# MLP phase: more seven-product quads, matmuls regrouped into high and low passes, and the ReLU-square, form and sum steps rescheduled

A Trainium2 kernel in raw Bass, reviewed for correctness before it was run.

## The reference

~~~python
import math
import jax, jax.numpy as jnp
from jax import lax
import numpy as np
D_MODEL = 2048
BATCH = 1
SEQ = 256
DEPTH = 1
ATTN_HEAD_DIM = 128
ATTN_HEADS = D_MODEL // ATTN_HEAD_DIM
ATTN_WIDTH = ATTN_HEADS * ATTN_HEAD_DIM
MOBA_BLOCK = 256
MOBA_TOPK = 3
QUERY_CHUNK = 32
SSM_EXPAND = 2
SSM_INNER = SSM_EXPAND * D_MODEL
SSM_HEAD_DIM = 64
SSM_HEADS = SSM_INNER // SSM_HEAD_DIM
SSM_GROUPS = 8
SSM_STATE = 128
SSM_CONV = 4
SSM_CHUNK = 128
SSM_CONV_DIM = SSM_INNER + 2 * SSM_GROUPS * SSM_STATE
N_BRANCHES = 2
D_FF = 4 * D_MODEL
IN_SPLITS = (ATTN_WIDTH, ATTN_WIDTH, ATTN_WIDTH, SSM_INNER, SSM_CONV_DIM, SSM_HEADS, N_BRANCHES * D_MODEL)
IN_COLS = 3 * ATTN_WIDTH + SSM_INNER + SSM_CONV_DIM + SSM_HEADS + N_BRANCHES * D_MODEL
EPS = 1e-6
NEG_INF = -1e30
kernel_name = "hybrid_moba_ssd_gated_block"
def rms_norm(x, w):
    xf = x.astype(jnp.float32)
    y = xf * lax.rsqrt(jnp.mean(jnp.square(xf), axis=-1, keepdims=True) + EPS)
    return (y * w.astype(jnp.float32)).astype(x.dtype)
def alibi_slopes(n_heads):
    return jnp.exp2(-8.0 * jnp.arange(1, n_heads + 1, dtype=jnp.float32) / n_heads)
def moba_attention(q, k, v, slopes):
    bsz, n_h, seq, dh = q.shape
    nb = -(-seq // MOBA_BLOCK)
    pad = nb * MOBA_BLOCK - seq
    kp = jnp.pad(k, ((0, 0), (0, 0), (0, pad), (0, 0)))
    vp = jnp.pad(v, ((0, 0), (0, 0), (0, pad), (0, 0)))
    k_blocks = kp.reshape(bsz, n_h, nb, MOBA_BLOCK, dh)
    v_blocks = vp.reshape(bsz, n_h, nb, MOBA_BLOCK, dh)
    k_mean = jnp.mean(k_blocks.astype(jnp.float32), axis=3)
    n_sel = max(1, min(MOBA_TOPK, nb - 1))
    scale = dh ** -0.5
    gather_blocks = jax.vmap(jax.vmap(lambda blocks, idx: blocks[idx]))
    blk_pos = jnp.arange(MOBA_BLOCK)
    def chunk_fn(c):
        q0 = c * QUERY_CHUNK
        qc = lax.dynamic_slice_in_dim(q, q0, QUERY_CHUNK, axis=2)
        t = q0 + jnp.arange(QUERY_CHUNK)
        own = q0 // MOBA_BLOCK
        gate = jnp.einsum('bhqd,bhnd->bhqn', qc.astype(jnp.float32), k_mean)
        gate = jnp.where(jnp.arange(nb) < own, gate, NEG_INF)
        _, sel = lax.top_k(gate, n_sel)
        sel_valid = sel < own
        kg = gather_blocks(k_blocks, sel)
        vg = gather_blocks(v_blocks, sel)
        s_sel = jnp.einsum('bhqd,bhqjkd->bhqjk', qc, kg).astype(jnp.float32) * scale
        pos_sel = sel[..., None] * MOBA_BLOCK + blk_pos
        dist_sel = (t[:, None, None] - pos_sel).astype(jnp.float32)
        s_sel = s_sel - slopes[:, None, None, None] * dist_sel
        s_sel = jnp.where(sel_valid[..., None], s_sel, NEG_INF)
        ko = lax.dynamic_slice_in_dim(kp, own * MOBA_BLOCK, MOBA_BLOCK, axis=2)
        vo = lax.dynamic_slice_in_dim(vp, own * MOBA_BLOCK, MOBA_BLOCK, axis=2)
        s_own = jnp.einsum('bhqd,bhkd->bhqk', qc, ko).astype(jnp.float32) * scale
        dist_own = t[:, None] - (own * MOBA_BLOCK + blk_pos)[None, :]
        s_own = jnp.where(dist_own >= 0, s_own - slopes[:, None, None] * dist_own.astype(jnp.float32), NEG_INF)
        logits = jnp.concatenate([s_sel.reshape(bsz, n_h, QUERY_CHUNK, n_sel * MOBA_BLOCK), s_own], axis=-1)
        p = jax.nn.softmax(logits, axis=-1)
        p_sel = p[..., :n_sel * MOBA_BLOCK].reshape(bsz, n_h, QUERY_CHUNK, n_sel, MOBA_BLOCK)
        p_own = p[..., n_sel * MOBA_BLOCK:]
        out = (jnp.einsum('bhqjk,bhqjkd->bhqd', p_sel, vg.astype(jnp.float32))
               + jnp.einsum('bhqk,bhkd->bhqd', p_own, vo.astype(jnp.float32)))
        return out.astype(q.dtype)
    outs = lax.map(chunk_fn, jnp.arange(seq // QUERY_CHUNK))
    return outs.transpose(1, 2, 0, 3, 4).reshape(bsz, n_h, seq, dh)
def causal_depthwise_conv(u, w, b):
    width = w.shape[0]
    out = lax.conv_general_dilated(
        u, w[:, None, :], window_strides=(1,), padding=[(width - 1, 0)],
        dimension_numbers=('NWC', 'WIO', 'NWC'), feature_group_count=u.shape[-1])
    return out + b
def ssd_chunked(x, dt, a, b_in, c_in):
    bsz, seq, n_h, p = x.shape
    g, n = b_in.shape[2], b_in.shape[3]
    hg = n_h // g
    ln = SSM_CHUNK
    nc = seq // ln
    xf = (x.astype(jnp.float32) * dt[..., None]).reshape(bsz, nc, ln, g, hg, p)
    la = (dt * a).reshape(bsz, nc, ln, g, hg)
    a_cum = jnp.cumsum(la, axis=2)
    bc = b_in.astype(jnp.float32).reshape(bsz, nc, ln, g, n)
    cc = c_in.astype(jnp.float32).reshape(bsz, nc, ln, g, n)
    seg = a_cum[:, :, :, None] - a_cum[:, :, None]
    causal = jnp.tril(jnp.ones((ln, ln), dtype=bool))[None, None, :, :, None, None]
    decay = jnp.exp(jnp.where(causal, seg, -jnp.inf))
    cb = jnp.einsum('bclgn,bcsgn->bclsg', cc, bc)
    y_diag = jnp.einsum('bclsgh,bcsghp->bclghp', cb[..., None] * decay, xf)
    decay_to_end = jnp.exp(a_cum[:, :, -1:] - a_cum)
    states = jnp.einsum('bclgn,bclghp->bcghpn', bc, xf * decay_to_end[..., None])
    chunk_decay = jnp.exp(a_cum[:, :, -1])
    def step(h, inp):
        st, dcy = inp
        return h * dcy[..., None, None] + st, h
    h0 = jnp.zeros((bsz, g, hg, p, n), jnp.float32)
    _, prev = lax.scan(step, h0, (states.swapaxes(0, 1), chunk_decay.swapaxes(0, 1)))
    prev = prev.swapaxes(0, 1)
    y_off = jnp.einsum('bclgn,bcghpn->bclghp', cc, prev) * jnp.exp(a_cum)[..., None]
    return (y_diag + y_off).reshape(bsz, seq, n_h, p)
def mamba2_branch(z, xbc, dt_raw, conv_w, conv_b, dt_bias, a_log, d_skip, norm_w):
    bsz, seq, _ = xbc.shape
    xbc = jax.nn.silu(causal_depthwise_conv(xbc, conv_w, conv_b))
    xs = xbc[..., :SSM_INNER].reshape(bsz, seq, SSM_HEADS, SSM_HEAD_DIM)
    b_in = xbc[..., SSM_INNER:SSM_INNER + SSM_GROUPS * SSM_STATE].reshape(bsz, seq, SSM_GROUPS, SSM_STATE)
    c_in = xbc[..., SSM_INNER + SSM_GROUPS * SSM_STATE:].reshape(bsz, seq, SSM_GROUPS, SSM_STATE)
    dt = jax.nn.softplus(dt_raw.astype(jnp.float32) + dt_bias.astype(jnp.float32))
    a = -jnp.exp(a_log.astype(jnp.float32))
    y = ssd_chunked(xs, dt, a, b_in, c_in) + xs.astype(jnp.float32) * d_skip.astype(jnp.float32)[:, None]
    y = y.reshape(bsz, seq, SSM_INNER) * jax.nn.silu(z.astype(jnp.float32))
    yg = y.reshape(bsz, seq, SSM_GROUPS, SSM_INNER // SSM_GROUPS)
    yg = yg * lax.rsqrt(jnp.mean(jnp.square(yg), axis=-1, keepdims=True) + EPS)
    y = yg.reshape(bsz, seq, SSM_INNER) * norm_w.astype(jnp.float32)
    return y.astype(z.dtype)
def setup_inputs(seed: int = 0) -> dict:
    key = jax.random.key(seed)
    ks = jax.random.split(key, 18)
    f32 = jnp.float32
    def normal(k, shape, scale):
        return jax.random.normal(k, shape, f32) * scale
    x = normal(ks[0], (BATCH, SEQ, D_MODEL), 1.0)
    mix_norm_w = 1.0 + normal(ks[1], (DEPTH, D_MODEL), 0.02)
    w_in = normal(ks[2], (DEPTH, D_MODEL, IN_COLS), D_MODEL ** -0.5)
    q_norm_w = 1.0 + normal(ks[3], (DEPTH, ATTN_HEAD_DIM), 0.02)
    k_norm_w = 1.0 + normal(ks[4], (DEPTH, ATTN_HEAD_DIM), 0.02)
    conv_w = normal(ks[5], (DEPTH, SSM_CONV, SSM_CONV_DIM), SSM_CONV ** -0.5)
    conv_b = normal(ks[6], (DEPTH, SSM_CONV_DIM), 0.01)
    dt0 = jnp.exp(jax.random.uniform(ks[7], (DEPTH, SSM_HEADS), f32, math.log(1e-3), math.log(1e-1)))
    dt_bias = dt0 + jnp.log(-jnp.expm1(-dt0))
    a_log = jnp.log(jax.random.uniform(ks[8], (DEPTH, SSM_HEADS), f32, 1.0, 16.0))
    d_skip = 1.0 + normal(ks[9], (DEPTH, SSM_HEADS), 0.02)
    ssm_norm_w = 1.0 + normal(ks[10], (DEPTH, SSM_INNER), 0.02)
    w_attn_out = normal(ks[11], (DEPTH, ATTN_WIDTH, D_MODEL), ATTN_WIDTH ** -0.5)
    w_ssm_out = normal(ks[12], (DEPTH, SSM_INNER, D_MODEL), SSM_INNER ** -0.5)
    w_out = normal(ks[13], (DEPTH, D_MODEL, D_MODEL), D_MODEL ** -0.5)
    mlp_norm_w = 1.0 + normal(ks[14], (DEPTH, D_MODEL), 0.02)
    w_up = normal(ks[15], (DEPTH, D_MODEL, D_FF), D_MODEL ** -0.5)
    w_down = normal(ks[16], (DEPTH, D_FF, D_MODEL), D_FF ** -0.5)
    return {"x": x, "mix_norm_w": mix_norm_w, "w_in": w_in, "q_norm_w": q_norm_w, "k_norm_w": k_norm_w,
            "conv_w": conv_w, "conv_b": conv_b, "dt_bias": dt_bias, "a_log": a_log, "d_skip": d_skip,
            "ssm_norm_w": ssm_norm_w, "w_attn_out": w_attn_out, "w_ssm_out": w_ssm_out, "w_out": w_out,
            "mlp_norm_w": mlp_norm_w, "w_up": w_up, "w_down": w_down}
def reference(x, mix_norm_w, w_in, q_norm_w, k_norm_w, conv_w, conv_b, dt_bias, a_log, d_skip,
              ssm_norm_w, w_attn_out, w_ssm_out, w_out, mlp_norm_w, w_up, w_down):
    bsz, seq, _ = x.shape
    slopes = alibi_slopes(ATTN_HEADS)
    split_points = []
    acc = 0
    for width in IN_SPLITS[:-1]:
        acc += width
        split_points.append(acc)
    h = x
    for layer in range(DEPTH):
        hn = rms_norm(h, mix_norm_w[layer])
        proj = hn @ w_in[layer]
        q, k, v, z, xbc, dt_raw, gate_logits = jnp.split(proj, split_points, axis=-1)
        q = rms_norm(q.reshape(bsz, seq, ATTN_HEADS, ATTN_HEAD_DIM), q_norm_w[layer]).transpose(0, 2, 1, 3)
        k = rms_norm(k.reshape(bsz, seq, ATTN_HEADS, ATTN_HEAD_DIM), k_norm_w[layer]).transpose(0, 2, 1, 3)
        v = v.reshape(bsz, seq, ATTN_HEADS, ATTN_HEAD_DIM).transpose(0, 2, 1, 3)
        attn = moba_attention(q, k, v, slopes).transpose(0, 2, 1, 3).reshape(bsz, seq, ATTN_WIDTH)
        y_attn = attn @ w_attn_out[layer]
        ssm = mamba2_branch(z, xbc, dt_raw, conv_w[layer], conv_b[layer], dt_bias[layer], a_log[layer],
                            d_skip[layer], ssm_norm_w[layer])
        y_ssm = ssm @ w_ssm_out[layer]
        gates = jax.nn.sigmoid(gate_logits.astype(jnp.float32)).astype(h.dtype)
        g_attn, g_ssm = gates[..., :D_MODEL], gates[..., D_MODEL:]
        h = h + (g_attn * y_attn + g_ssm * y_ssm) @ w_out[layer]
        u = rms_norm(h, mlp_norm_w[layer]) @ w_up[layer]
        h = h + jnp.square(jax.nn.relu(u)) @ w_down[layer]
    return h
_drawn_inputs = setup_inputs
def setup_inputs(seed=0):
    import zlib
    import numpy as np
    out = dict(_drawn_inputs(seed))
    spreads = {}
    factors = {'mix_norm_w': 3.267,
     'q_norm_w': 8.0,
     'k_norm_w': 8.0,
     'conv_b': 7.886,
     'd_skip': 200.0,
     'ssm_norm_w': 16.128,
     'mlp_norm_w': 10.126}
    for name, (base, spread) in spreads.items():
        noise = np.random.default_rng([zlib.crc32(name.encode()), seed]).standard_normal(out[name].shape)
        drawn = base * np.exp(spread * noise) if base else spread * noise
        out[name] = __import__('jax').numpy.asarray(drawn.astype(out[name].dtype))
    for name, factor in factors.items():
        out[name] = (out[name] * factor).astype(out[name].dtype)
    return out
~~~

## The kernel before

This version passed the check below.

Parts that the change does not touch are left out, as marked.

~~~python
import concourse.bass as bass
from concourse import mybir
from contextlib import ExitStack
D = 2048
T = 256
P = 128
NTOK = T // P
HD = 128
NH = D // HD
INNER = 2 * D
SHD = 64
SNH = INNER // SHD
GROUPS = 8
HG = SNH // GROUPS
GW = INNER // GROUPS
NST = 128
EPS = 1e-6
Q0, K0, V0 = 0, D, 2 * D
Z0 = 3 * D
XBC0 = Z0 + INNER
DT0 = XBC0 + (INNER + 2 * GROUPS * NST)
GATE0 = DT0 + SNH
COLS = 512
KT = D // P
UK = 2
US = KT // UK
SLOTS = 4
LEAD = 3
XLEAD = 2
B_QKV = 0
B_CONV = 12
B_SSD = 24
B_GATE = 40
B_SSM = 44
B_OUT = 52
B_MLP = 56
QUADS = 8
PAIRS = 16
M0 = B_MLP * US
UP_SEVEN = (0, 3, 5)
UP_SEVEN_LATE = (0, 3)
DOWN_SEVEN = (0, 3, 5)
DOWN_SEVEN_FIRST = (0,)
UP_ORDER = (0, 1, 2, 3, 4, 5, 6, 7)
UP_ORDER_LATE = (0, 1, 2, 4, 3, 5, 6, 7)
DOWN_ORDER = (0, 1, 2, 3, 4, 5, 6, 7)
DOWN_ORDER_LATE = (0, 1, 2, 3, 4, 5, 6, 7)
def seven(m):
    if m == 0:
        return ()
    return (UP_SEVEN, UP_SEVEN_LATE, DOWN_SEVEN_FIRST, DOWN_SEVEN)[m % 4]
def quads(m):
    order = (UP_ORDER, UP_ORDER_LATE, DOWN_ORDER, DOWN_ORDER_LATE)[m % 4]
    if m < PAIRS - 1:
        return [(True, s) if s in seven(m) else (False, ((s, 0), (s, 1))) for s in order]
    head = [(True, s) if s in seven(m) else (False, ((s, 0), (s, 1))) for s in order[:6]]
    return head + [(False, ((order[6], 0), (order[7], 0))), (False, ((order[6], 1), (order[7], 1)))]
def sevens_before(m, j=0):
    return sum(len(seven(i)) for i in range(m)) + sum(1 for k in range(j) if quads(m)[k][0])
def seven_pairs_before(m):
    return sum(1 for i in range(m) if seven(i))
def seven_downs_before(m):
    return sum(1 for i in range(m) if seven(i) and i % 4 >= 2)
H_SUMS = 1 if UP_SEVEN else 0
SUMS_AT = (6, 5, 5, 6)
FORMS_MADE = ((1, 4), (2, 1), (2, 3))
FORMS_HI = ((1, 4), (2, 2), (2, 4))
FORMS_LO = ((1, 5), (2, 5), (2, 6))
JOIN_AT = {1: (3, 5), 2: (3, 4)}
LOW_AT = {1: (4, 6), 2: (3, 4)}
def forms_before(n):
    return 4 * H_SUMS + sum(3 for q in range(PAIRS // 4) for s in DOWN_SEVEN if 4 * q + s // 2 < n)
def follow(m, j, n):
    return m + (j + n) // QUADS, (j + n) % QUADS
def is_seven(m, j):
    return 0 <= m < PAIRS and quads(m)[j][0]
def early(m, j):
    return is_seven(m, j) and not is_seven(*follow(m, j, -1)) and not is_seven(*follow(m, j, -2))
def build(nc, x, mix_norm_w, w_in, q_norm_w, k_norm_w, conv_w, conv_b, dt_bias, a_log, d_skip, ssm_norm_w,
          w_attn_out, w_ssm_out, w_out, mlp_norm_w, w_up, w_down, out):
    f32 = mybir.dt.float32
    f32r = mybir.dt.float32r
    i32 = mybir.dt.int32
    u16 = mybir.dt.uint16
    ALU = mybir.AluOpType
    ACT = mybir.ActivationFunctionType
    AX = mybir.AxisListType
# ... lines 88 to 90 left out
    with ctx:
        BASE = 16512
        KB = 1024
# ... lines 94 to 153 left out
        BT = sb("BT", "D", 0, [P, GROUPS, T])
        CT = sb("CT", "D", 8 * KB, [P, GROUPS, T])
# ... lines 156 to 169 left out
        M = sb("M", "W", 0, [P, HG, P])
# ... lines 171 to 212 left out
        NPAR = 306
        par = small("par", [P, NPAR])
        MIX_C, MLP_C, SSM_C, CB_C, QN_C, KN_C, CW_C = 0, 16, 32, 64, 112, 113, 114
# ... lines 216 to 230 left out
        arows = nc.dram_tensor("arows", [NTOK, GROUPS, HG, P], f32, kind="Internal").ap()
# ... lines 232 to 243 left out
        X_BANK = [6, 7, 4, 5, 2, 3, 6, 7]
        def x_bank(i, kk):
            return 3 if (i, kk) == (0, 1) else X_BANK[i]
        banks = ctx.enter_context(nc.psum_tensor("ps", [P, 8, 512], f32))
        ps = [banks[:, i, :] for i in range(8)]
        SETS = [(ps[0], ps[1]), (ps[2], ps[3]), (ps[4], ps[5])]
        def sem(name):
            return ctx.enter_context(nc.semaphore(name))
# ... lines 252 to 418 left out
        def _(sp):
# ... lines 420 to 451 left out
            def r_turn(n, a):
# ... lines 453 to 456 left out
                else:
                    if n:
                        sp.wait_ge(f_joined, n - 1)
                    src, dst = r_half0[:, a, :, :], f_half0
                sp.dma_start_transpose(dst[:, a, :, :], src.rearrange("p t n -> p (t n)")).then_inc(r_turned, 16)
            def c_turn(m, a):
                sp.wait_ge(c_halved, m + 1)
# ... lines 464 to 498 left out
            def load_block(b, w, row0, col0, gate=None, conv=None, q=None, k=None, probs=None, m=None, h=None):
                for s in range(SLOTS if isinstance(b, int) and b == 0 else 0, US):
                    sp.wait_ge(lo_ready, US * b + s - SLOTS + 1)
                    src = w[bass.ds(row0 + s * UK * P, UK * P), bass.ds(col0, COLS)]
                    sp.dma_start(raw[s % SLOTS][:, :, :], src.rearrange("(k p) n -> p k n", p=P)) \
# ... lines 504 to 586 left out
            def mlp_loads(m):
                for j in range(QUADS):
# ... lines 589 to 591 left out
                    if seven_:
                        sp.wait_ge(lo_ready, M0 + 2 * n - 4)
                        sp.dma_start(tiles[:, 1:3, :], mlp_src(m, what, 0)).then_inc(raw_in[raw_slot(m, j, 0)], 16)
                        sp.dma_start(tiles[:, 0:4:3, :], mlp_src(m, what, 1)).then_inc(raw_in[raw_slot(m, j, 1)], 16)
                    else:
                        for i, (s, a) in enumerate(what):
                            if n < 2:
                                sp.wait_ge(lo_ready, M0 + 2 * n + i - 3)
                            elif n > 2:
                                sp.wait_ge(lo_ready, M0 + 2 * n + i - 5)
                            sp.dma_start(tiles[:, 2 * i:2 * i + 2, :], mlp_src(m, s, a)) \
                                .then_inc(raw_in[raw_slot(m, j, i)], 16)
# ... lines 604 to 611 left out
            TURN_AT = (5, 6)
            for m in range(PAIRS):
                mlp_loads(m)
            sp.wait_ge(c_free, 2 * PAIRS - 2)
            if DOWN_SEVEN:
                sp.wait_ge(h_step, 2 * seven_downs_before(PAIRS - 1))
            sp.dma_start(out[:, 0:2 * COLS].rearrange("(t p) n -> p t n", p=P), h[:, :, 0:2 * COLS]).then_inc(stored, 16)
            sp.wait_ge(h_final, 1)
# ... lines 620 to 627 left out
        def _(pe):
            mm = nc.tensor.matmul
            def transpose(dst, src):
                return nc.tensor.transpose(dst, src, ident[:, :])
            def first_unit(hi, lo, between):
                for kk in range(UK):
                    pe.wait_ge(xT_hi_done, kk + 1)
                    pe.wait_ge((half_hi, hi_ready)[kk], 1)
                    for t in range(NTOK):
                        mm(SETS[0][t][:, :], hi[:, kk, t * P:(t + 1) * P], whi[0][:, kk, :], start=(kk == 0), stop=False)
# ... lines 638 to 640 left out
                    if kk == 0:
                        between()
                    pe.wait_ge((half_lo, lo_ready)[kk], 1)
                    for t in range(NTOK):
                        last = mm(SETS[0][t][:, :], hi[:, kk, t * P:(t + 1) * P], wlo[0][:, kk, :], start=False,
                                  stop=False)
                last.then_inc(unit_used, 1)
            def unit_by_parts(s, hi, lo):
                pe.wait_ge(xT_hi_done, 2 * s + 2)
                pe.wait_ge(hi_ready, s + 1)
                for t in range(NTOK):
                    for kk in range(UK):
                        mm(SETS[0][t][:, :], hi[:, s * UK + kk, t * P:(t + 1) * P], whi[s][:, kk, :], start=False, stop=False)
                pe.wait_ge(xT_lo_done, 2 * s + 2)
                for t in range(NTOK):
                    for kk in range(UK):
                        mm(SETS[0][t][:, :], lo[:, s * UK + kk, t * P:(t + 1) * P], whi[s][:, kk, :], start=False, stop=False)
                pe.wait_ge(lo_ready, s + 1)
                for t in range(NTOK):
                    for kk in range(UK):
                        last = mm(SETS[0][t][:, :], hi[:, s * UK + kk, t * P:(t + 1) * P], wlo[s][:, kk, :], start=False,
                                  stop=False)
                last.then_inc(unit_used, 1)
            def stream(b, k, uses, hi, lo, kt0=0, ready=None, after=None, first=None, from_unit=0):
                if later(uses):
                    pe.wait_ge(set_free[k], uses)
                for s in range(from_unit, US):
                    if ready:
                        ready(s)
                    pe.wait_ge(hi_ready, US * b + s + 1)
                    pe.wait_ge(lo_ready, US * b + s + 1)
                    sl = s % SLOTS
                    for t in range(NTOK):
# ... lines 674 to 681 left out
                        if first and t == 0 and s == US - 1:
                            last.then_inc(first, 1)
                    last.then_inc(unit_used, 1)
                    for f in (after or {}).get(s, ()):
                        f()
# ... lines 687 to 907 left out
            C_BANK = ((0, 1), (6, 7))
            P1_BANK, P6_BANK, P5_BANK, P7_BANK = 2, 3, 4, 5
            def mlp_pair(m):
                up = m % 4 < 2
                x_hi, x_lo = (hT_hi, hT_lo) if up else (fT_hi, fT_lo)
                s_hi, s_lo = (hs_hi, hs_lo) if up else (fs_hi, fs_lo)
                forms = UP_SEVEN if up else DOWN_SEVEN
                plan = quads(m)
                left = [0] * 8
                for seven_, what in plan:
                    if seven_:
                        for bank in (P1_BANK, P6_BANK, P5_BANK, P7_BANK, 0, 1, 6):
                            left[bank] += 1
                    else:
                        for _, a in what:
                            for t in range(NTOK):
                                left[C_BANK[t][a]] += UK
                begun = [False] * 8
                def product(bank, xh, xl, wh, wl):
                    first = not begun[bank]
                    begun[bank] = True
                    left[bank] -= 1
                    if bank in (0, 1, 6, 7) and first and m:
                        pe.wait_ge(c_free, 2 * m - 1 if bank < 2 else 2 * m)
                    dst = ps[bank]
                    mm(dst, xh, wh, start=first, stop=False)
                    mm(dst, xh, wl, start=False, stop=False)
                    return mm(dst, xl, wh, start=False, stop=(left[bank] == 0))
                def classical(j, what):
                    for i, (s, a) in enumerate(what):
                        n = M0 + 2 * (QUADS * m + j) + i
                        sl = n % SLOTS
                        inputs_ready(s)
                        pe.wait_ge(hi_ready, n + 1)
                        pe.wait_ge(lo_ready, n + 1)
                        for t in range(NTOK):
                            for kk in range(UK):
                                kt = UK * s + kk
                                last = product(C_BANK[t][a], x_hi[:, kt, t * P:(t + 1) * P], x_lo[:, kt, t * P:(t + 1) * P],
                                               whi[sl][:, kk, :], wlo[sl][:, kk, :])
                            if m == PAIRS - 1 and j == QUADS - 1 and i == 1 and t == 0:
                                last.then_inc(tail_pe, 1)
                        last.then_inc(unit_used, 1)
                        if m == 0 and j == 0 and i == 1:
                            h_transposes()
                def seven_products(j, s):
                    n = M0 + 2 * (QUADS * m + j)
                    v = sevens_before(m, j)
                    wh, wl = whi4[n // 2 % 2], wlo4[n // 2 % 2]
                    f = forms.index(s)
                    inputs_ready(s)
                    if up and v == 0:
                        pe.wait_ge(sums_lo, 1)
                    if not up:
                        pe.wait_ge(sums_lo, H_SUMS + len(DOWN_SEVEN) * (m // 4) + f + 1)
                    if not any(begun[2:6]) and seven_pairs_before(m):
                        pe.wait_ge(u_done, 3 * seven_pairs_before(m))
                    def x_tile(kk, t):
                        return x_hi[:, UK * s + kk, t * P:(t + 1) * P], x_lo[:, UK * s + kk, t * P:(t + 1) * P]
                    def x_form(i):
                        return s_hi[:, f, i, :], s_lo[:, f, i, :]
                    def w_tile(i):
                        return wh[:, i, :], wl[:, i, :]
                    def t_tile(i):
                        return t_hi_[:, i, :], t_lo_[:, i, :]
                    def p1():
                        pe.wait_ge(hi_ready, n + 1)
                        pe.wait_ge(lo_ready, n + 1)
                        product(P1_BANK, *x_tile(0, 0), *w_tile(1)).then_inc(unit_used, 1)
                    def p2_p3():
                        product(0, *x_tile(1, 0), *w_tile(2))
                        pe.wait_ge(hi_ready, n + 2)
                        pe.wait_ge(lo_ready, n + 2)
                        product(1, *x_form(3), *w_tile(3)).then_inc(unit_used, 1)
                    def p5_p7():
                        pe.wait_ge(t_hi, 2 * v + 1)
                        pe.wait_ge(t_lo, 2 * v + 1)
                        product(P5_BANK, *x_form(0), *t_tile(0))
                        product(P7_BANK, *x_form(2), *t_tile(1)).then_inc(t_used, 1)
                    def p6():
                        pe.wait_ge(t_hi, 2 * v + 2)
                        pe.wait_ge(t_lo, 2 * v + 2)
                        product(P6_BANK, *x_form(1), *t_tile(2))
                    def p4():
                        product(6, *x_tile(1, 1), *t_tile(3)).then_inc(t_used, 1)
                    p1()
                    if j == 0:
                        p5_p7()
                        p6()
                        p2_p3()
                    else:
                        p2_p3()
                        p5_p7()
                        p6()
                    p4()
                def inputs_ready(s):
                    if m == 0:
                        pe.wait_ge(hT_lo_done, 8 if s < 4 else 12 if s < 6 else KT)
                    if m % 4 == 2:
                        pe.wait_ge(fT_lo_done, 4 * (m // 4) + s // 2 + 1)
                for j, (seven_, what) in enumerate(plan):
                    if seven_:
                        seven_products(j, what)
                    else:
                        classical(j, what)
            pe.wait_ge(set_free[0], 26)
            for m in range(PAIRS):
                mlp_pair(m)
        @block.scalar
        def _(act):
            A = nc.scalar.activation
            def split(b, s):
                if s >= US:
                    b, s = b + 1, s - US
                act.wait_ge(raw_in[s % SLOTS], 16 * ((US // SLOTS) * b + s // SLOTS + 1))
                if not (isinstance(b, int) and b == 0 and s < SLOTS):
                    act.wait_ge(unit_used, US * b + s - SLOTS + 1)
                A(whi[s % SLOTS][:, :, :], raw[s % SLOTS][:, :, :], ACT.Copy).then_inc(hi_ready, 1)
            def steps(b, work=None, last=False, early=None):
                for s in range(US):
                    for f in (early or {}).get(s, ()):
# ... lines 1029 to 1033 left out
            def block_done(b):
                act.wait_ge(unit_used, US * b + US)
            act.dma_start(prow[0:KT, 3, :], mix_norm_w[0].rearrange("(a b) -> a b", b=P)).then_inc(mix_loaded, 16)
            act.wait_ge(blank_ready, 1)
# ... lines 1038 to 1040 left out
            act.wait_ge(mix_ready, 1)
            def x_hi(i):
                def f(kks=(0, 1)):
                    if i or 1 in kks:
# ... lines 1045 to 1054 left out
            act.wait_ge(raw_in[0], 16)
            A(whi[0][:, 1, :], raw[0][:, 1, :], ACT.Copy).then_inc(hi_ready, 1)
            x_hi(1)()
            split(0, 1)
            x_hi(2)()
            split(0, 2)
            def x_squares():
                for t in range(NTOK):
                    A(xjunk[t][:, :], x_in[:, t, :], ACT.Square, accum_out=xss[:, t:t + 1]).then_inc(xsq_done, 1)
            def dtw_round():
                act.wait_ge(dtw_loaded, 16)
# ... lines 1066 to 1217 left out
            def conv_first(m):
# ... lines 1219 to 1229 left out
                return f
            def conv_silu(m, dst):
                def f():
                    act.wait_ge(c_tap, 12 * m + 12)
                    A(dst, cacc[:, :, :], ACT.Silu).then_inc(c_silu, 1)
                return f
            def x_halve(m):
# ... lines 1237 to 1432 left out
            steps(B_OUT + 3, {1: [h_halve(2), h_squares(2)], 4: [h_hi_joined(1)], 7: [h_hi_joined(2)]})
            def mlp_hi(m, j, only=None):
                seven_, what = quads(m)[j]
                n = M0 + 2 * (QUADS * m + j)
                src, dst = raw4[(QUADS * m + j) % 3], whi4[n // 2 % 2]
                if not seven_:
                    for i in range(2) if only is None else only:
                        act.wait_ge(raw_in[raw_slot(m, j, i)], raw_count(m, j, i))
                        act.wait_ge(unit_used, n + i - SLOTS + 1)
                        A(dst[:, 2 * i:2 * i + 2, :], src[:, 2 * i:2 * i + 2, :], ACT.Copy).then_inc(hi_ready, 1)
                    return
                act.wait_ge(raw_in[raw_slot(m, j, 0)], raw_count(m, j, 0))
                act.wait_ge(unit_used, n - 2)
                A(dst[:, 1:3, :], src[:, 1:3, :], ACT.Copy).then_inc(hi_ready, 1)
                act.wait_ge(raw_in[raw_slot(m, j, 1)], raw_count(m, j, 1))
                A(dst[:, 3, :], src[:, 3, :], ACT.Copy).then_inc(hi_ready, 1)
            def t_round(m, j):
                v = sevens_before(m, j)
                act.wait_ge(t_made, 3 * v + 1)
                A(t_hi_[:, 0:2, :], t_sum[:, 0:2, :], ACT.Copy).then_inc(t_hi, 1)
                act.wait_ge(t_made, 3 * v + 3)
                A(t_hi_[:, 2:4, :], t_sum[:, 2:4, :], ACT.Copy).then_inc(t_hi, 1)
            def p1_copy(m):
                act.wait_ge(t_used, 2 * sevens_before(m + 1))
                if (m - 1) % 4 < 2:
                    act.wait_ge(r_turned, 64 * ((m - 1) // 4 * 2 + (m - 1) % 4 + 1))
                elif seven(m - 1):
                    act.wait_ge(h_step, 2 * seven_downs_before(m))
                A(ust[:, 0, :], ps[2], ACT.Copy).then_inc(p1_copied, 1)
            def relu(m):
                for t in range(NTOK):
                    pair = ust[:, 2 * t:2 * t + 2, :]
                    if seven(m):
                        act.wait_ge(c_free, 2 * m + t + 1)
                        A(pair, pair, ACT.Relu, scale=rstd2[:, t:t + 1]).then_inc(r_ready, 1)
                    else:
                        act.wait_ge(unit_used, M0 + 2 * QUADS * (m + 1))
                        if m == 0:
                            act.wait_ge(rstd2_ready, 1)
                        elif t == 0 and seven_downs_before(m):
                            act.wait_ge(h_step, 2 * seven_downs_before(m))
                        A(pair, banks[:, 6 * t:6 * t + 2, :], ACT.Relu, scale=rstd2[:, t:t + 1]).then_inc(c_free, 1)
            def square(m):
                p = m // 4 * 2 + m % 4
                if seven(m):
                    act.wait_ge(r_ready, p + 2 * sum(1 for i in range(m + 1) if i % 4 < 2 and seven(i)))
                else:
                    act.wait_ge(c_free, 2 * m + 2)
                A(ust[:, :, :], ust[:, :, :], ACT.Square).then_inc(r_ready, 1)
            def r_halve(m, a):
                p = m // 4 * 2 + m % 4
                dst = r_half1[:, :, 0:NTOK, :] if a else r_half0[:, :, :, :]
                if a:
                    act.wait_ge(r_halved, 2 * p + 1)
                else:
                    act.wait_ge(r_ready, p + 1 + 2 * sum(1 for i in range(m + 1) if i % 4 < 2 and seven(i)))
                    if p:
                        act.wait_ge(f_joined, 2 * p)
                A(dst, ust[:, a:4:2, :].bitcast(u16).rearrange("p t (n a) -> p a t n", a=2), ACT.Copy).then_inc(r_halved, 1)
            def f_hi(m, a):
                p = m // 4 * 2 + m % 4
                k = 2 * (m % 4) + a
                n = 2 * p + a
                act.wait_ge(r_turned, 32 * n + 32)
                if n:
                    act.wait_ge(fT_lo_done, n)
                    act.wait_ge(sums_made, forms_before(n))
                src = f_half1 if a else f_half0
                for pl in range(2):
                    i = A(halves(f_st[:, :, :].rearrange("p c t -> p (c t)"))[:, pl, :].rearrange("p (c t l) -> p c t l", c=4, t=NTOK),
                          src[:, pl, :, :].rearrange("p (t c) l -> p c t l", t=NTOK), ACT.Copy)
                i.then_inc(f_joined, 1)
                act.wait_ge(f_joined, n + 1)
                A(fT_hi[:, 4 * k:4 * k + 4, :], f_st[:, :, :], ACT.Copy).then_inc(fT_hi_done, 1)
            def f_sums_hi(q, i):
                act.wait_ge(sums_made, 4 * H_SUMS + 3 * (len(DOWN_SEVEN) * q + i + 1))
# ... lines 1509 to 1517 left out
            for m in range(PAIRS):
                before = m - 1 if m and (m - 1) % 4 < 2 else None
                if m == 0:
                    mlp_hi(0, 1, only=(1,))
                for j in range(QUADS):
                    nxt = follow(m, j, 1)
                    if j == SUMS_AT[m % 4] and seven(m):
                        p1_copy(m)
                    if m == 1 and j == 0:
                        mlp_hi(*nxt, only=(0,))
                        relu(0)
                        mlp_hi(*nxt, only=(1,))
                    elif (m or j) and nxt[0] < PAIRS:
                        mlp_hi(*nxt)
                        roundings(*nxt)
                    if before is not None:
                        if j == 0:
                            if before:
                                relu(before)
                            square(before)
                        if j in (1, 2):
                            r_halve(before, j - 1)
                        if j in JOIN_AT[m % 4]:
                            f_hi(before, JOIN_AT[m % 4].index(j))
                    if (m % 4, j) in FORMS_HI:
                        f_sums_hi(m // 4, FORMS_HI.index((m % 4, j)))
                    if m == 0 and j == 1:
                        h_hi()
                    if m == 0 and j == 2:
                        h_squares(3)()
                    if m == 0 and j == 5 and UP_SEVEN:
                        h_sums_hi()
            act.wait_ge(h_final, 4)
            act.dma_start(out[P:T, 3 * COLS + T:4 * COLS], h[:, 1, 3 * COLS + T:4 * COLS]).then_inc(stored, 16)
        @block.vector
        def _(dve):
            V = nc.vector
            def split(b, s):
                if s >= US:
                    b, s = b + 1, s - US
                dve.wait_ge(hi_ready, US * b + s + 1)
                V.tensor_tensor(wlo[s % SLOTS][:, :, :], raw[s % SLOTS][:, :, :], fp(whi[s % SLOTS][:, :, :]),
                                ALU.subtract).then_inc(lo_ready, 1)
            def steps(b, work=None, last=False, early=None):
                for s in range(US):
                    for f in (early or {}).get(s, ()):
# ... lines 1564 to 1568 left out
            def block_done(b):
                dve.wait_ge(unit_used, US * b + US)
            V.memset(blank[:, :], 0.0).then_inc(blank_ready, 1)
            dve.wait_ge(mix_ready, 1)
            def x_lo(i):
                def f(kks=(0, 1)):
                    for kk in kks:
# ... lines 1576 to 1582 left out
            dve.wait_ge(half_hi, 1)
            V.tensor_tensor(wlo[0][:, 0, :], raw[0][:, 0, :], fp(whi[0][:, 0, :]), ALU.subtract).then_inc(half_lo, 1)
            x_lo(0)((1,))
            dve.wait_ge(hi_ready, 1)
            V.tensor_tensor(wlo[0][:, 1, :], raw[0][:, 1, :], fp(whi[0][:, 1, :]), ALU.subtract).then_inc(lo_ready, 1)
            x_lo(1)()
            split(0, 1)
# ... lines 1590 to 1603 left out
            def dt_chain():
                X, NG, NX, E_, W_, L_, R_, S_ = (t[:, :, :] for t in dts)
# ... lines 1606 to 1996 left out
            H_DONE = (0, 4, 8, 12)
# ... lines 1998 to 2036 left out
            def h_mean():
# ... lines 2038 to 2040 left out
                V.tensor_scalar(hs2[:, :], hs2[:, :], 1.0 / D, EPS, ALU.mult, ALU.add).then_inc(hmean_step, 1)
            def mlp_lo(m, j, only=None):
                seven_, what = quads(m)[j]
                n = M0 + 2 * (QUADS * m + j)
                src, hi, lo = raw4[(QUADS * m + j) % 3], whi4[n // 2 % 2], wlo4[n // 2 % 2]
                if not seven_:
                    if only is not None:
                        dve.wait_ge(hi_ready, n + only + 1)
                        part = slice(2 * only, 2 * only + 2)
                        V.tensor_tensor(lo[:, part, :], src[:, part, :], fp(hi[:, part, :]), ALU.subtract).then_inc(lo_ready, 1)
                        return
                    for i in range(2):
                        dve.wait_ge(hi_ready, n + i + 1)
                        part = slice(2 * i, 2 * i + 2)
                        V.tensor_tensor(lo[:, part, :], src[:, part, :], fp(hi[:, part, :]), ALU.subtract).then_inc(lo_ready, 1)
                    return
                v = sevens_before(m, j)
                for i, part in enumerate((slice(1, 3), slice(3, 4))):
                    dve.wait_ge(hi_ready, n + i + 1)
                    V.tensor_tensor(lo[:, part, :], src[:, part, :], fp(hi[:, part, :]), ALU.subtract).then_inc(lo_ready, 1)
                for i in range(2):
                    part = slice(2 * i, 2 * i + 2)
                    dve.wait_ge(t_hi, 2 * v + i + 1)
                    if i:
                        dve.wait_ge(t_made, 3 * v + 3)
                    V.tensor_tensor(t_lo_[:, part, :], t_sum[:, part, :], fp(t_hi_[:, part, :]), ALU.subtract) \
                        .then_inc(t_lo, 1)
            def t_sums(m, j):
                v = sevens_before(m, j)
                src = raw4[(QUADS * m + j) % 3]
                dve.wait_ge(raw_in[raw_slot(m, j, 0)], raw_count(m, j, 0))
                dve.wait_ge(raw_in[raw_slot(m, j, 1)], raw_count(m, j, 1))
                if v:
                    dve.wait_ge(t_used, 2 * v)
                V.tensor_tensor(t_sum[:, 0:2, :], src[:, 0:1, :].to_broadcast([P, 2, COLS]), src[:, 1:4:2, :],
                                ALU.subtract).then_inc(t_made, 1)
# ... lines 2077 to 2080 left out
            def u_sums(m):
                v = seven_pairs_before(m)
                dve.wait_ge(p1_copied, v + 1)
                V.tensor_tensor(ust[:, 3, :], ps[3], ust[:, 0, :], ALU.add).then_inc(u_done, 1)
                dve.wait_ge(u_done, 3 * v + 1)
                V.tensor_tensor(ust[:, 1:3, :], banks[:, 4:6, :], ust[:, 3:4, :].to_broadcast([P, 2, COLS]), ALU.add) \
                    .then_inc(u_done, 1)
                dve.wait_ge(u_done, 3 * v + 2)
                V.tensor_tensor(ust[:, 3, :], ps[4], ust[:, 2, :], ALU.add).then_inc(u_done, 1)
            def up_sums(m):
                dve.wait_ge(unit_used, M0 + 2 * QUADS * (m + 1))
                dve.wait_ge(u_done, 3 * seven_pairs_before(m) + 3)
                for t in range(NTOK):
# ... lines 2094 to 2098 left out
            def h_from_banks(m):
                dve.wait_ge(unit_used, M0 + 2 * QUADS * (m + 1))
                if m > 3 and seven(m):
                    dve.wait_ge(h_step, 2 * seven_downs_before(m) - 2)
# ... lines 2103 to 2114 left out
            def h_last():
                m = PAIRS - 1
                n = M0 + 2 * QUADS * m
                dve.wait_ge(unit_used, n + 2 * QUADS - 2)
                if seven(m):
                    dve.wait_ge(h_step, 2 * seven_downs_before(m + 1))
# ... lines 2121 to 2126 left out
                V.tensor_tensor(v, v, ps[1], ALU.add).then_inc(h_final, 1)
                dve.wait_ge(unit_used, n + 2 * QUADS)
                v = h[:, 1, 3 * COLS:3 * COLS + T]
                V.tensor_tensor(v, v, ps[7][:, 0:T], ALU.add).then_inc(h_final, 1)
                v = h[:, 1, 3 * COLS + T:4 * COLS]
                V.tensor_tensor(v, v, ps[7][:, T:2 * T], ALU.add).then_inc(h_final, 1)
            def f_sums(q, i):
                v = 4 * H_SUMS + 3 * (len(DOWN_SEVEN) * q + i)
                c = UK * (DOWN_SEVEN[i] % 2)
                dve.wait_ge(f_joined, 4 * q + DOWN_SEVEN[i] // 2 + 1)
                a11, a12 = f_st[:, c, 0:P], f_st[:, c + 1, 0:P]
                a21, a22 = f_st[:, c, P:T], f_st[:, c + 1, P:T]
# ... lines 2139 to 2144 left out
            def f_sums_lo(q, i):
                dve.wait_ge(sums_hi, H_SUMS + len(DOWN_SEVEN) * q + i + 1)
                V.tensor_tensor(fs_lo[:, i, :, :], fs_sum[:, i, :, :], fp(fs_hi[:, i, :, :]), ALU.subtract) \
                    .then_inc(sums_lo, 1)
            def f_lo(m, a):
                p = m // 4 * 2 + m % 4
                k = 2 * (m % 4) + a
# ... lines 2152 to 2154 left out
            def h_sums():
                dve.wait_ge(hT_lo_done, KT)
                dve.wait_ge(unit_used, M0)
                for i, s in enumerate(UP_SEVEN):
                    x = V.tensor_tensor(hv[:, i, :, :, :].rearrange("p k t l -> p (k t l)"),
# ... lines 2160 to 2170 left out
                V.tensor_tensor(hs_sum[:, 0:n, 3, :], a12, hs_sum[:, 0:n, 1, :], ALU.subtract).then_inc(sums_made, 1)
            def h_sums_lo():
                n = len(UP_SEVEN)
                dve.wait_ge(sums_hi, 1)
                V.tensor_tensor(hs_lo[:, 0:n, :, :], hs_sum[:, 0:n, :, :], fp(hs_hi[:, 0:n, :, :]), ALU.subtract) \
                    .then_inc(sums_lo, 1)
            def bank_sums(m):
                if m % 4 >= 2:
                    h_from_banks(m)
                elif seven(m):
                    up_sums(m)
            for m in range(PAIRS):
                k = m % 4
                if m == 0:
                    mlp_lo(0, 1, only=1)
                    h_lo_joined(2)()
                for j in range(QUADS):
                    nxt = follow(m, j, 1)
                    if early(*follow(m, j, 2)):
                        t_sums(*follow(m, j, 2))
                    if m and j == 0:
                        if (m - 1) % 4 >= 2:
                            mlp_lo(*nxt, only=0)
                        bank_sums(m - 1)
                        if (m - 1) % 4 < 2:
                            mlp_lo(*nxt, only=0)
                        mlp_lo(*nxt, only=1)
                    elif j and nxt[0] < PAIRS:
                        if is_seven(*nxt) and not early(*nxt):
                            t_sums(*nxt)
                        mlp_lo(*nxt)
                    if (k, j) in FORMS_MADE:
                        f_sums(m // 4, FORMS_MADE.index((k, j)))
                    if (k, j) in FORMS_LO:
                        f_sums_lo(m // 4, FORMS_LO.index((k, j)))
                    if m and k in LOW_AT and j in LOW_AT[k]:
                        f_lo(m - 1, LOW_AT[k].index(j))
                    if m and j == 1 and (m - 1) % 4 >= 2 and seven(m - 1):
                        h_from_sums(m - 1)
                    if j == SUMS_AT[k] and seven(m):
                        u_sums(m)
                    if j == 7 and m == PAIRS - 1 and seven(m):
                        h_from_sums(m)
                    if m == 0 and j == 1:
                        h_lo()
                    if m == 0 and j == 3:
                        h_mean()
                    if m == 0 and j == 4 and UP_SEVEN:
                        h_sums()
                    if m == 0 and j == 5 and UP_SEVEN:
                        h_sums_lo()
            h_last()
        @block.gpsimd
        def _(pool):
            G = nc.gpsimd
# ... lines 2226 to 2249 left out
            def load_params():
# ... lines 2251 to 2260 left out
                for w, dst in ((dt_bias, dbias), (a_log, alog), (d_skip, dskip)):
                    pool.dma_start(dst[:, :], w[0].partition_broadcast(P)).then_inc(row_loaded, 16)
            pool.wait_ge(half_in, 16)
            G.tensor_copy(whi[0][:, 0, :], raw[0][:, 0, :]).then_inc(half_hi, 1)
            pool.wait_ge(x_T, 5)
            load_params()
# ... lines 2267 to 2352 left out
_INS = ["x", "mix_norm_w", "w_in", "q_norm_w", "k_norm_w", "conv_w", "conv_b", "dt_bias", "a_log", "d_skip",
        "ssm_norm_w", "w_attn_out", "w_ssm_out", "w_out", "mlp_norm_w", "w_up", "w_down"]
def kernel(**inputs):
# ... lines 2356 to 2360 left out
    for name in _INS:
        a = np.ascontiguousarray(inputs[name])
        arrays[f"in_{name}"] = a
        args.append(nc.dram_tensor(f"in_{name}", a.shape, mybir.dt.from_np(a.dtype), kind="ExternalInput").ap())
    args.append(nc.dram_tensor("out_h", (1, T, D), mybir.dt.float32, kind="ExternalOutput").ap())
# ... lines 2366 to 2369 left out
~~~

## The change

The change uses the seven-product (Strassen-Winograd) scheme in more quads of the MLP: three per late up pair, and quads 0 and 5 in the first down pair. On the tensor engine each product is divided into a `high` part, which needs only the rounded weights, and a `low` part, which needs the residual. Matmuls can then start before the vector engine has finished the residual. The square is split in two so that the first half can be transposed sooner, and the input-form and weight-sum steps move to slots that suit the new order.

~~~diff
--- before.py
+++ after.py
@@ -37,13 +37,13 @@
 QUADS = 8
 PAIRS = 16
 M0 = B_MLP * US
 UP_SEVEN = (0, 3, 5)
-UP_SEVEN_LATE = (0, 3)
+UP_SEVEN_LATE = (0, 3, 5)
 DOWN_SEVEN = (0, 3, 5)
-DOWN_SEVEN_FIRST = (0,)
+DOWN_SEVEN_FIRST = (0, 5)
 UP_ORDER = (0, 1, 2, 3, 4, 5, 6, 7)
-UP_ORDER_LATE = (0, 1, 2, 4, 3, 5, 6, 7)
+UP_ORDER_LATE = (0, 1, 2, 3, 4, 5, 6, 7)
 DOWN_ORDER = (0, 1, 2, 3, 4, 5, 6, 7)
 DOWN_ORDER_LATE = (0, 1, 2, 3, 4, 5, 6, 7)
 def seven(m):
     if m == 0:
@@ -61,12 +61,13 @@
     return sum(1 for i in range(m) if seven(i))
 def seven_downs_before(m):
     return sum(1 for i in range(m) if seven(i) and i % 4 >= 2)
 H_SUMS = 1 if UP_SEVEN else 0
-SUMS_AT = (6, 5, 5, 6)
+SUMS_AT = (6, 6, 6, 6)
+SUMS_LATE = ((1, 6), (2, 3))
 FORMS_MADE = ((1, 4), (2, 1), (2, 3))
-FORMS_HI = ((1, 4), (2, 2), (2, 4))
-FORMS_LO = ((1, 5), (2, 5), (2, 6))
+FORMS_HI = ((1, 4), (2, 2), (2, 3))
+FORMS_LO = ((1, 5), (2, 3), (2, 4))
 JOIN_AT = {1: (3, 5), 2: (3, 4)}
 LOW_AT = {1: (4, 6), 2: (3, 4)}
 def forms_before(n):
     return 4 * H_SUMS + sum(3 for q in range(PAIRS // 4) for s in DOWN_SEVEN if 4 * q + s // 2 < n)
@@ -922,31 +923,36 @@
                         for _, a in what:
                             for t in range(NTOK):
                                 left[C_BANK[t][a]] += UK
                 begun = [False] * 8
-                def product(bank, xh, xl, wh, wl):
+                def high(bank, xh, xl, wh):
                     first = not begun[bank]
                     begun[bank] = True
-                    left[bank] -= 1
                     if bank in (0, 1, 6, 7) and first and m:
                         pe.wait_ge(c_free, 2 * m - 1 if bank < 2 else 2 * m)
-                    dst = ps[bank]
-                    mm(dst, xh, wh, start=first, stop=False)
-                    mm(dst, xh, wl, start=False, stop=False)
-                    return mm(dst, xl, wh, start=False, stop=(left[bank] == 0))
+                    mm(ps[bank], xh, wh, start=first, stop=False)
+                    mm(ps[bank], xl, wh, start=False, stop=False)
+                def low(bank, xh, wl):
+                    left[bank] -= 1
+                    return mm(ps[bank], xh, wl, start=False, stop=(left[bank] == 0))
                 def classical(j, what):
                     for i, (s, a) in enumerate(what):
                         n = M0 + 2 * (QUADS * m + j) + i
                         sl = n % SLOTS
+                        at_end = m == PAIRS - 1 and j == QUADS - 1 and i == 1
                         inputs_ready(s)
                         pe.wait_ge(hi_ready, n + 1)
-                        pe.wait_ge(lo_ready, n + 1)
-                        for t in range(NTOK):
-                            for kk in range(UK):
-                                kt = UK * s + kk
-                                last = product(C_BANK[t][a], x_hi[:, kt, t * P:(t + 1) * P], x_lo[:, kt, t * P:(t + 1) * P],
-                                               whi[sl][:, kk, :], wlo[sl][:, kk, :])
-                            if m == PAIRS - 1 and j == QUADS - 1 and i == 1 and t == 0:
+                        for tiles in ((0,), (1,)) if at_end else ((0, 1),):
+                            for t in tiles:
+                                for kk in range(UK):
+                                    kt = UK * s + kk
+                                    high(C_BANK[t][a], x_hi[:, kt, t * P:(t + 1) * P], x_lo[:, kt, t * P:(t + 1) * P],
+                                         whi[sl][:, kk, :])
+                            pe.wait_ge(lo_ready, n + 1)
+                            for t in tiles:
+                                for kk in range(UK):
+                                    last = low(C_BANK[t][a], x_hi[:, UK * s + kk, t * P:(t + 1) * P], wlo[sl][:, kk, :])
+                            if at_end and tiles == (0,):
                                 last.then_inc(tail_pe, 1)
                         last.then_inc(unit_used, 1)
                         if m == 0 and j == 0 and i == 1:
                             h_transposes()
@@ -965,42 +971,50 @@
                     def x_tile(kk, t):
                         return x_hi[:, UK * s + kk, t * P:(t + 1) * P], x_lo[:, UK * s + kk, t * P:(t + 1) * P]
                     def x_form(i):
                         return s_hi[:, f, i, :], s_lo[:, f, i, :]
-                    def w_tile(i):
-                        return wh[:, i, :], wl[:, i, :]
-                    def t_tile(i):
-                        return t_hi_[:, i, :], t_lo_[:, i, :]
-                    def p1():
-                        pe.wait_ge(hi_ready, n + 1)
-                        pe.wait_ge(lo_ready, n + 1)
-                        product(P1_BANK, *x_tile(0, 0), *w_tile(1)).then_inc(unit_used, 1)
-                    def p2_p3():
-                        product(0, *x_tile(1, 0), *w_tile(2))
-                        pe.wait_ge(hi_ready, n + 2)
-                        pe.wait_ge(lo_ready, n + 2)
-                        product(1, *x_form(3), *w_tile(3)).then_inc(unit_used, 1)
-                    def p5_p7():
-                        pe.wait_ge(t_hi, 2 * v + 1)
-                        pe.wait_ge(t_lo, 2 * v + 1)
-                        product(P5_BANK, *x_form(0), *t_tile(0))
-                        product(P7_BANK, *x_form(2), *t_tile(1)).then_inc(t_used, 1)
-                    def p6():
-                        pe.wait_ge(t_hi, 2 * v + 2)
-                        pe.wait_ge(t_lo, 2 * v + 2)
-                        product(P6_BANK, *x_form(1), *t_tile(2))
-                    def p4():
-                        product(6, *x_tile(1, 1), *t_tile(3)).then_inc(t_used, 1)
-                    p1()
+                    p1, p2, p3 = (P1_BANK, x_tile(0, 0), 1), (0, x_tile(1, 0), 2), (1, x_form(3), 3)
+                    p5, p7, p6, p4 = (P5_BANK, x_form(0), 0), (P7_BANK, x_form(2), 1), (P6_BANK, x_form(1), 2), (6, x_tile(1, 1), 3)
+                    def own_high(*products):
+                        for bank, (xh, xl), i in products:
+                            pe.wait_ge(hi_ready, n + (2 if i == 3 else 1))
+                            high(bank, xh, xl, wh[:, i, :])
+                    def own_low(product):
+                        bank, (xh, xl), i = product
+                        pe.wait_ge(lo_ready, n + (2 if i == 3 else 1))
+                        return low(bank, xh, wl[:, i, :])
+                    def sum_high(*products):
+                        for bank, (xh, xl), i in products:
+                            pe.wait_ge(t_hi, 2 * v + 1 + i // 2)
+                            high(bank, xh, xl, t_hi_[:, i, :])
+                    def sum_low(product):
+                        bank, (xh, xl), i = product
+                        pe.wait_ge(t_lo, 2 * v + 1 + i // 2)
+                        return low(bank, xh, t_lo_[:, i, :])
                     if j == 0:
-                        p5_p7()
-                        p6()
-                        p2_p3()
+                        own_high(p1)
+                        sum_high(p5, p7)
+                        own_low(p1).then_inc(unit_used, 1)
+                        sum_low(p5)
+                        sum_low(p7).then_inc(t_used, 1)
+                        sum_high(p6)
+                        sum_low(p6)
+                        own_high(p2, p3)
+                        own_low(p2)
+                        own_low(p3).then_inc(unit_used, 1)
+                        sum_high(p4)
+                        sum_low(p4).then_inc(t_used, 1)
                     else:
-                        p2_p3()
-                        p5_p7()
-                        p6()
-                    p4()
+                        own_high(p1, p2, p3)
+                        own_low(p1).then_inc(unit_used, 1)
+                        own_low(p2)
+                        own_low(p3).then_inc(unit_used, 1)
+                        sum_high(p5, p7)
+                        sum_low(p5)
+                        sum_low(p7).then_inc(t_used, 1)
+                        sum_high(p6, p4)
+                        sum_low(p6)
+                        sum_low(p4).then_inc(t_used, 1)
                 def inputs_ready(s):
                     if m == 0:
                         pe.wait_ge(hT_lo_done, 8 if s < 4 else 12 if s < 6 else KT)
                     if m % 4 == 2:
@@ -1471,24 +1485,23 @@
                             act.wait_ge(rstd2_ready, 1)
                         elif t == 0 and seven_downs_before(m):
                             act.wait_ge(h_step, 2 * seven_downs_before(m))
                         A(pair, banks[:, 6 * t:6 * t + 2, :], ACT.Relu, scale=rstd2[:, t:t + 1]).then_inc(c_free, 1)
-            def square(m):
+            def square(m, a):
                 p = m // 4 * 2 + m % 4
-                if seven(m):
-                    act.wait_ge(r_ready, p + 2 * sum(1 for i in range(m + 1) if i % 4 < 2 and seven(i)))
-                else:
+                if a == 0 and not seven(m):
                     act.wait_ge(c_free, 2 * m + 2)
-                A(ust[:, :, :], ust[:, :, :], ACT.Square).then_inc(r_ready, 1)
+                elif a == 0:
+                    act.wait_ge(r_ready, 4 * p)
+                A(ust[:, a:4:2, :], ust[:, a:4:2, :], ACT.Square).then_inc(r_ready, 1)
             def r_halve(m, a):
                 p = m // 4 * 2 + m % 4
                 dst = r_half1[:, :, 0:NTOK, :] if a else r_half0[:, :, :, :]
+                act.wait_ge(r_ready, 4 * p + 1 + a)
                 if a:
                     act.wait_ge(r_halved, 2 * p + 1)
-                else:
-                    act.wait_ge(r_ready, p + 1 + 2 * sum(1 for i in range(m + 1) if i % 4 < 2 and seven(i)))
-                    if p:
-                        act.wait_ge(f_joined, 2 * p)
+                elif p:
+                    act.wait_ge(f_joined, 2 * p)
                 A(dst, ust[:, a:4:2, :].bitcast(u16).rearrange("p t (n a) -> p a t n", a=2), ACT.Copy).then_inc(r_halved, 1)
             def f_hi(m, a):
                 p = m // 4 * 2 + m % 4
                 k = 2 * (m % 4) + a
@@ -1533,11 +1546,14 @@
                     if before is not None:
                         if j == 0:
                             if before:
                                 relu(before)
-                            square(before)
-                        if j in (1, 2):
-                            r_halve(before, j - 1)
+                            square(before, 0)
+                        if j == 1:
+                            r_halve(before, 0)
+                            square(before, 1)
+                        if j == 2:
+                            r_halve(before, 1)
                         if j in JOIN_AT[m % 4]:
                             f_hi(before, JOIN_AT[m % 4].index(j))
                     if (m % 4, j) in FORMS_HI:
                         f_sums_hi(m // 4, FORMS_HI.index((m % 4, j)))
@@ -2185,27 +2201,25 @@
                     mlp_lo(0, 1, only=1)
                     h_lo_joined(2)()
                 for j in range(QUADS):
                     nxt = follow(m, j, 1)
-                    if early(*follow(m, j, 2)):
+                    if early(*follow(m, j, 2)) and (k, j) not in SUMS_LATE:
                         t_sums(*follow(m, j, 2))
                     if m and j == 0:
-                        if (m - 1) % 4 >= 2:
-                            mlp_lo(*nxt, only=0)
                         bank_sums(m - 1)
-                        if (m - 1) % 4 < 2:
-                            mlp_lo(*nxt, only=0)
-                        mlp_lo(*nxt, only=1)
+                        mlp_lo(*nxt)
                     elif j and nxt[0] < PAIRS:
                         if is_seven(*nxt) and not early(*nxt):
                             t_sums(*nxt)
                         mlp_lo(*nxt)
+                    if early(*follow(m, j, 2)) and (k, j) in SUMS_LATE:
+                        t_sums(*follow(m, j, 2))
+                    if m and k in LOW_AT and j in LOW_AT[k]:
+                        f_lo(m - 1, LOW_AT[k].index(j))
                     if (k, j) in FORMS_MADE:
                         f_sums(m // 4, FORMS_MADE.index((k, j)))
                     if (k, j) in FORMS_LO:
                         f_sums_lo(m // 4, FORMS_LO.index((k, j)))
-                    if m and k in LOW_AT and j in LOW_AT[k]:
-                        f_lo(m - 1, LOW_AT[k].index(j))
                     if m and j == 1 and (m - 1) % 4 >= 2 and seven(m - 1):
                         h_from_sums(m - 1)
                     if j == SUMS_AT[k] and seven(m):
                         u_sums(m)
~~~

## The check

The check is the build for the chip, then a run in the instruction-level simulator with its race detector on. The run must end, and the outputs must be finite and agree with the reference within bounds. The ways it can end:

A. it passes
B. a data race: two accesses to the same memory (SBUF, PSUM or DRAM) that nothing orders, a PSUM bank conflict among them
C. a semaphore race: a wait that different increments can meet, or an increment or clear that is not ordered with a wait and can change what the wait sees
D. deadlock or hang: instructions wait on each other for ever, whether the build finds the cycle, the simulator stops, or the run times out
E. NaN or inf turns up in an output or on the way
F. wrong values: finite, but they differ from the reference by more than the check allows
G. a read of memory that was never written or still holds another tile's data, or an access out of bounds
H. the build refuses the kernel: no space, an operand or instruction that the hardware rules do not allow, or a check of the builder such as low-precision accumulation
I. the chip stops the program with an error

## The review, before the run

**Form chain, pair 4q+2 (riskiest).** Quad 5 is now a seven, with `f = DOWN_SEVEN.index(5) = 2`, so PE waits for `sums_lo >= 1+3q+3`.
- ACT (2,3) runs `mlp_hi(m,4)`, the roundings, `f_hi(before,0)`, then `f_sums_hi(q,2)`.
- DVE (2,3) runs `mlp_lo(m,4)`, the late `t_sums(m,5)`, `f_lo`, `f_sums(q,2)`, then `f_sums_lo(q,1)`.
- `f_hi` with n=4q+2 needs `fT_lo_done` 4q+2 (DVE (1,6)) and form 1 (DVE (2,1)).
- `f_sums(q,2)` needs `f_joined` 4q+3, from that `f_hi`. `f_sums_hi(q,2)` follows it in ACT order, so there is no cycle.
- `f_hi` with n=4q+3 at ACT (2,4) waits for all three forms and for `fT_lo_done` 4q+3, so `f_st` is not overwritten under `f_lo` or `f_sums` in their swapped order.
- `f_sums_lo(q,2)` at DVE (2,4) lets PE's quad 5 go. Nothing before it needs quad 5. `sums_hi` and `sums_lo` still rise in index order.

**r_ready counts.** Pair 0 adds only two squares. Each later up pair adds two ReLUs and two squares.
- Before pair p's squares the count is 2+4(p-1)+2 = 4p, which matches `act.wait_ge(r_ready, 4 * p)`.
- `r_halve` waits for 4p+1+a. For p=0 that is 1 and 2, also right.
- All up pairs after 0 have sevens, so the formula holds.

**ust reuse.** `square(m,1)` touches tiles 1 and 3 after `r_halve(m,0)` has read tiles 0 and 2. `r_halve(m,1)` still waits for `r_halved` 2p+1, which also covers `r_half1` if it overlays those even tiles. `p1_copy`, now at quad 6 for every pair, waits for `r_turned` or `h_step` before it overwrites `ust`.

**Weight buffers.**
- In a seven, the first `unit_used` follows `own_low(p1)`. Tile 0 of the rounded weights is not read there, so tiles 0:2 are free.
- The second follows the lows of p2 and p3, so tiles 2:4 are free. Both branches keep this.
- `mlp_hi` for a seven waits for `n - 2`, the whole quad two back.
- `wlo` is guarded through `hi_ready`.

**Weight sums.**
- `t_used` follows `sum_low(p7)` (tiles 0,1) and `sum_low(p4)` (tiles 2,3). `t_sums` waits for 2v.
- `t_hi` and `t_lo` waits are 2v+1+i//2, the right halves.
- `SUMS_LATE` moves a call after `mlp_lo(j+1)`, still before `mlp_lo(j+2)`. The two tests exclude each other, so it happens exactly once.
- Quad (1,3) is early and (1,5) is not, so (1,5) takes the other `t_sums` call.

**PSUM.**
- `high` sets start on first touch and, on banks 0, 1, 6 and 7 after pair 0, waits for `c_free` there. `low` counts `left` down and sets stop. All highs of a product precede its low, so the last matmul on each bank is the stopping low.
- Each group owns a full 2 KiB bank, so start clears no other group's bits, as the Trainium skill's "PSUM — Partial Sum Buffer" page requires.
- `u_sums` reads banks 3–5 after `p1_copied`, which follows the last `t_used`. Quads 6 and 7 write only banks 0, 1, 6 and 7. The next pair waits for `u_done`.
- At the end `tail_pe` still follows tile 0's last matmul.

**DVE at (m,0).** `bank_sums(m-1)` now always precedes `mlp_lo(m,1)`. It waits for pair m-1's units, whose residuals came earlier, and for `u_done` or `h_step` counts of earlier steps. PE's quad (m,0) gets `c_free` from it, or from `relu(0)` when m=1.

**Raw loads.** A seven load waits for 2n-4, which is quad n-3 complete. `t_sums` of that quad precedes its `lo_ready` increments.

**Numerics.** The same three products are summed in another order, with a few more seven-product quads. The added rounding should be small.

**Least trusted.** The (2,3)/(2,4) join, form and residual handshake deserves the least trust. The body of `roundings` is not shown. Rounding at the quad's own step or one step earlier both work with the late `t_sums`.

A 87%, B 3%, C 1%, D 5%, E 0.5%, F 2%, G 0.5%, H 0.5%, I 0.5%.

Forecast: A.

## The result

The version passed the check. It also gave the right result on a Trainium2 chip.

## Why

The version passed the simulator check and gave the right result on a Trainium2 chip. No run with a part left out is shown, so each slip below is worked out from the code and was not run.

**Forms against the new seven in the first down pair.** `DOWN_SEVEN_FIRST = (0, 5)` makes quad 5 of pair 4q+2 a seven. PE stops there at `pe.wait_ge(sums_lo, H_SUMS + len(DOWN_SEVEN) * (m // 4) + f + 1)`, with f = 2, before its first product.
- DVE gives the last of these increments in `f_sums_lo(q, 2)`, which `FORMS_LO` now places at (2, 4).
- Its inputs come earlier. `f_sums(q, 2)` runs on DVE at (2, 3), after ACT's `f_hi` at (2, 3) raises `f_joined` to 4q+3. ACT's `f_sums_hi(q, 2)` comes after that `f_hi` in the same step.
- With the old (2, 6) for the third entry there would have been a cycle. In DVE order, `mlp_lo(m, 7)` stands before `f_sums_lo` in step 6 and waits for `hi_ready` of quad 7. In ACT order, step 6 starts with `p1_copy(m)`, which waits for quad 5's `t_used`; `mlp_hi(m, 7)` comes after it. PE cannot finish quad 5 without `sums_lo`.
- The old entry was sound in the version before, because quad 5 of that pair was classical there.

**The staging tile `f_st`.** `f_lo` now precedes `f_sums` in a DVE step. The next `f_hi` waits for both users: `act.wait_ge(fT_lo_done, n)` and `act.wait_ge(sums_made, forms_before(n))`. The swap therefore exposes nothing.

**Split square.** Pair 0 adds 2 to `r_ready`, and every later up pair adds 2 ReLUs and 2 squares. Before pair p's squares the count is 4p, and `act.wait_ge(r_ready, 4 * p + 1 + a)` names exactly one square. The old formula in `r_halve` gives 4 for m = 1. After the split, pair 0's two squares and pair 1's two ReLUs already reach 4, so the copy could have started before the square landed.

**Copy out of the seven banks.** `SUMS_AT` is now 6 for every pair, one step after the last seven at quad 5. `p1_copy` waits for `2 * sevens_before(m + 1)`, which includes quad 5. At step 4 it would have stood before `mlp_hi(m, 5)` in ACT order and waited for the quad that this call feeds.

**High and low passes.** `high` opens the bank with `start=first`, on banks 0, 1, 6 and 7 after the `c_free` wait; for banks 2 to 5 the first seven of a pair waits for `u_done`. `low` counts `left` down and sets stop. Every high of a product is issued before its low, so the stopping matmul is the last on its bank. Within a pair each bank holds one running sum: p2, p3 and p4 add into the classical sums in banks 0, 1 and 6, and start is set once per bank.

Releases follow the last reader. `unit_used` comes after `own_low(p1)` and `own_low(p3)`, and `t_used` after `sum_low(p7)` and `sum_low(p4)`. A release attached to a high could have let a residual tile be rewritten before its low had read it.

**Moved DVE steps.** `SUMS_LATE` selects one of two opposite tests around `mlp_lo`, so each early `t_sums` is issued once. `bank_sums(m - 1)` now precedes `mlp_lo(m, 1)`. Its printed waits are for units of pair m-1, whose residuals DVE has already produced, and for `u_done` or `h_step` counts of earlier steps.

**Not settled.** The body of `roundings` and parts of the turn steps on the sync queue are left out. That they fit the new order rests on the passing run. The error margin is not shown either, only that the outputs were within bounds.

## On a chip

The Trainium skill's page "PSUM — Partial Sum Buffer" says that a group whose bits are cleared by another gives wrong numbers and no error. Here the chip run gave the right result, which closes this for that run. How much the engine timing varies between chip runs is not shown.

## The review in hindsight

The forecast of A was right. The deciding step was the trace of steps (2,3) and (2,4) across three engines, ending in "`f_sums_lo(q,2)` at DVE (2,4) lets PE's quad 5 go. Nothing before it needs quad 5." That is a place where a new consumer was put earlier than the old schedule could feed it.

The `r_ready` count was also done with numbers, for pair 0 and for later pairs, and it matched the code.

The review did not work out what the old schedule entries would have done. Doing so shows that moving the third `FORMS_LO` entry was necessary and not only a matter of speed. It also left the rounding step open and said that either place works, which holds for the printed waits.

## What to carry to other kernels

When a change makes a step use a value earlier, list the producers on each engine in code order and check that none of them stands behind work that waits for the new consumer. When one instruction that increments a semaphore is split in two, recount every wait on it from the first trip, because an old threshold may be met by other increments. When matmuls are regrouped, check that start is on the first and stop on the last matmul of each sum, that no start clears the bits of another open sum in the same bank, and that each buffer release follows the last reader.
